# A change to a kernel

A Trainium2 kernel in raw Bass for eight cores. Each change is traced through the code before it is run; then its result is given, and at the end why.

## The inputs

From the reference program:

~~~python
D_MODEL = 1024
BATCH = 8
SEQ = 2048
DEPTH = 4
N_MIXERS = 3
N_A_LAYERS = (DEPTH + 2) // 3
N_B_LAYERS = (DEPTH + 1) // 3
N_C_LAYERS = DEPTH // 3
A_CHUNK = 128
A_GROUPS = 8
A_WIDTH = 3 * D_MODEL
A_GROUP_DIM = A_WIDTH // A_GROUPS
B_WIDTH = D_MODEL
B_WINDOWS = (2, 4, 8, 16)
B_GROUPS = len(B_WINDOWS)
B_GROUP_DIM = B_WIDTH // B_GROUPS
C_WIDTH = D_MODEL
C_KERNEL = 31
MLP_HIDDEN = 4 * D_MODEL
EPS = 1e-6
kernel_name = "interleaved_gmlp_pool_conformer_trunk"
def setup_inputs(seed: int = 0) -> dict:
    key = jax.random.key(seed)
    ks = iter(jax.random.split(key, 32))
    def nrm(shape, scale):
        return jax.random.normal(next(ks), shape, jnp.float32) * scale
    def gain(shape, noise=0.05):
        return 1.0 + nrm(shape, noise)
    na, nb, nc = N_A_LAYERS, N_B_LAYERS, N_C_LAYERS
    return {
        "x": nrm((BATCH, SEQ, D_MODEL), 1.0),
        "norm_mix": gain((DEPTH, D_MODEL)),
        "norm_mlp": gain((DEPTH, D_MODEL)),
        "norm_final": gain((D_MODEL,)),
        "a_w_in": nrm((na, D_MODEL, 2 * A_WIDTH), D_MODEL ** -0.5),
        "a_b_in": nrm((na, 2 * A_WIDTH), 0.01),
        "a_vn_g": gain((na, A_WIDTH)),
        "a_vn_b": nrm((na, A_WIDTH), 0.01),
        "a_w_s": nrm((na, A_GROUPS, A_CHUNK, A_CHUNK), A_CHUNK ** -0.5),
        "a_b_s": gain((na, A_GROUPS, A_CHUNK), 0.1),
        "a_w_out": nrm((na, A_WIDTH, D_MODEL), A_WIDTH ** -0.5),
        "b_w_in": nrm((nb, D_MODEL, B_WIDTH), D_MODEL ** -0.5),
        "b_w_grp": nrm((nb, B_GROUPS, B_GROUP_DIM, B_GROUP_DIM), B_GROUP_DIM ** -0.5),
        "b_b_grp": nrm((nb, B_GROUPS, B_GROUP_DIM), 0.01),
        "b_scale": gain((nb, B_WIDTH), 0.1),
        "b_w_out": nrm((nb, B_WIDTH, D_MODEL), B_WIDTH ** -0.5),
        "c_w_in": nrm((nc, D_MODEL, 2 * C_WIDTH), D_MODEL ** -0.5),
        "c_w_dw": nrm((nc, C_KERNEL, C_WIDTH), C_KERNEL ** -0.5),
        "c_b_dw": nrm((nc, C_WIDTH), 0.01),
        "c_ln_g": gain((nc, C_WIDTH)),
        "c_ln_b": nrm((nc, C_WIDTH), 0.01),
        "c_w_out": nrm((nc, C_WIDTH, D_MODEL), C_WIDTH ** -0.5),
        "m_w1": nrm((DEPTH, D_MODEL, MLP_HIDDEN), D_MODEL ** -0.5),
        "m_w2": nrm((DEPTH, MLP_HIDDEN, D_MODEL), MLP_HIDDEN ** -0.5),
    }
~~~

## The kernel

This version passes the check below. Parts that the changes do not touch are left out, as marked.

~~~python
import numpy as np
from contextlib import ExitStack
import concourse.bass as bass
import concourse.mybir as mybir
from concourse.bass_utils import run_bass_kernel_spmd
F32 = mybir.dt.float32
F32R = mybir.dt.float32r
BF16 = mybir.dt.bfloat16
AF = mybir.ActivationFunctionType
ALU = mybir.AluOpType
DSIZE = {F32: 4, F32R: 4, BF16: 2}
D = 1024
KC = 8
AW = 3072
ACJ = 24
# ... lines 16 to 24 left out
    def add(name, ncols):
        nonlocal n
        cols[name] = n
        n += ncols
# ... lines 29 to 32 left out
    for ia in range(2):
# ... lines 34 to 55 left out
    for ia in range(2):
# ... lines 57 to 66 left out
class Res:
    live = []
    def __init__(self, lo=None, hi=None):
        self.lo, self.hi = lo, hi
        self.w = set()
        self.r = set()
        self.subs = []
        self.dead = False
        if lo is not None:
            keep = []
            for o in Res.live:
                if o.lo < hi and lo < o.hi:
                    self.r |= o.used()
                    o.kill()
                    if o.lo < lo:
                        keep.append(Res._rest(o, o.lo, lo))
                    if o.hi > hi:
                        keep.append(Res._rest(o, hi, o.hi))
                else:
                    keep.append(o)
            keep.append(self)
            Res.live = keep
    def used(self):
        u = self.w | self.r
        for x in self.subs:
            u |= x.used()
        return u
    def kill(self):
        self.dead = True
        for x in self.subs:
            x.kill()
    @staticmethod
    def _rest(o, lo, hi):
        n = Res()
        n.lo, n.hi, n.r, n.dead = lo, hi, o.used(), True
        return n
    def split(self, n):
        l = []
        for _ in range(n):
            x = Res()
            x.w, x.r = set(self.w), self.used()
            l.append(x)
        self.subs += l
        return l
# ... lines 111 to 115 left out
class Bank(Res):
    def __init__(self):
        super().__init__()
        self.refs = []
        self.phys = None
    def v(self, f=lambda t: t[:]):
        return Lazy(self, f)
def _r(a):
    return a.get() if isinstance(a, Lazy) else a
def I(_method, *args, **kwargs):
    return lambda e: getattr(e, _method)(*[_r(a) for a in args], **{k: _r(v) for k, v in kwargs.items()})
# ... lines 127 to 133 left out
class Sched:
# ... lines 135 to 143 left out
    def dma_key(self, name):
        self.dma_keys.append(name)
        return name
    def op(self, eng, fns, rd=(), wr=(), cost=0.1, dma=None, nbytes=0, table=None, after=(), tag="", port=False, lat=None):
        if not isinstance(fns, (list, tuple)):
            fns = [fns]
        o = Op()
        o.i, o.eng, o.fns, o.cost, o.dma, o.nbytes, o.table, o.tag = len(self.ops), eng, fns, cost, dma, nbytes, table, tag
        o.lat = self.DMA_LAT if lat is None else lat
        o.port = port or (eng == "pool" and dma is None)
        deps = set(after)
        banks = []
        for r in rd:
            assert not r.dead, tag
            deps |= r.w
        for r in wr:
            assert not r.dead, tag
            deps |= r.used()
        for r in rd:
            r.r.add(o.i)
        for r in wr:
            r.w = {o.i}
            r.r = set()
            r.subs = []
        for r in list(rd) + list(wr):
            if isinstance(r, Bank) and r not in banks:
                banks.append(r)
                r.refs.append(o.i)
        deps.discard(o.i)
        o.deps, o.banks = deps, banks
        self.ops.append(o)
        return o.i
# ... lines 176 to 283 left out
    def emit(self, block, banks):
# ... lines 285 to 335 left out
        def play(eng):
            def body(e):
# ... lines 338 to 341 left out
                for lst, o in plan[eng]:
# ... lines 343 to 349 left out
                    o.fns[-1](e).then_inc(sems[o.pos], 1 if o.dma is None else 16)
# ... lines 351 to 363 left out
def c_pe(n, cols=512):
    return n * (cols * 0.4167 + 1.5) * 1e-3 if cols >= 256 else n * 0.06
def c_act(n=512):
    return 0.19 + n / 1250.0
def c_dve(n=512, mode=1):
    return 0.155 + n / (960.0 * mode)
def c_pool(n=512):
    return 0.2 + n / 470.0
NSLOT = 5
SLOT_ELEMS = 4096
NSQ = 3
KB = 1024
HT_OFF = 0
SM_OFF = 70 * KB
def build_program(S, layers, final):
    assert S % 512 == 0
    NT = S // 512
    nc = bass.Bass("TRN2", target_bir_lowering=False)
    es = ExitStack()
    Res.live = []
    sc = Sched(nc, es)
    kinds = sorted(set(l % 3 for l in layers))
    dram = {}
    def din(name, shape):
        dram[name] = nc.dram_tensor(name, list(shape), F32, kind="ExternalInput").ap()
    din("x", (NT, 128, KC, 512))
    din("pvec", (128, NPCOL))
    if 0 in kinds:
        din("a_w_in", (2, 12, 128, 4096))
# ... lines 393 to 399 stand in the diff
        din("b_w_out", (1, 2, 128, 4096))
    if 2 in kinds:
        assert S == 2048
        din("c_w_in", (1, 4, 128, 4096))
        din("c_taps", (1, 4, 128, 32 * 48))
        din("c_b_dw", (D,))
        din("c_w_out", (1, 2, 128, 4096))
        x_spill = nc.dram_tensor("x_spill", [NT, 128, 5, 512], F32, kind="Internal").ap()
    if layers:
        din("m_w1", (4, 16, 128, 2048))
        din("m_w2", (4, 16, 128, 2048))
    out_d = nc.dram_tensor("out", [NT, 128, KC, 512], F32, kind="ExternalOutput").ap()
    top = nc.sbuf_usable_end
    cur = [(nc.sbuf_base + 31) // 32 * 32]
    used = {}
    def place(name, shape, dt, off, nres):
        used[name] = used.get(name, 0) + 1
# ... lines 417 to 420 left out
    def pers(name, shape, dt, nres=1):
        t, rs, size = place(name, shape, dt, cur[0], nres)
# ... lines 423 to 425 left out
    xT, x_r = pers("xT", (128, KC, S), F32, KC * NT)
    x_part = {}
    def xr(kc, tt, cs=slice(0, 512)):
        return x_part[(kc, tt, cs.start)] if cs.stop - cs.start < 512 else x_r[kc * NT + tt]
    xs = lambda kc, tt: xT[:, kc, tt * 512:(tt + 1) * 512]
    ring = []
# ... lines 432 to 443 left out
    for i in range(NSQ):
        t, (r,) = pers(f"sq{i}", (128, 512), F32)
        sqb.append((t, nc.alloc_sbuf_tensor_at(f"sqr{i}", [128, 512], F32R, offset=r.lo), r))
    sacc, (sacc_r,) = pers("sacc", (128, 512), F32)
    acc1, (acc1_r,) = pers("acc", (128, 512), F32R)
    rsb = [pers(f"rs{i}", (128, 512), F32) for i in range(2)]
    Z0 = cur[0]
    def zone(name, shape, dt, off, nres=1):
        return place(name, shape, dt, Z0 + off, nres)[:2]
    def xzone(name, shape, dt, off, nres=1):
        assert off + int(np.prod(shape[1:])) * DSIZE[dt] <= 5 * 4 * S
        return place(name, shape, dt, X_OFF + 3 * 4 * S + off, nres)[:2]
    if layers:
        m_pre = nc.dram_tensor("m_pre", [2, 16, 128, 2048], BF16, kind="Internal").ap()
        pre_r = [[Res() for _ in range(16)] for _ in range(2)]
# ... lines 459 to 472 stand in the diff
        n = a * b // parts
        rs = r.split(parts) if parts > 1 else [r]
# ... lines 475 to 481 stand in the diff
        return sc.op("sp", I("dma_start", out=out, in_=in_), rd=rd, wr=wr, cost=0.06, dma=sc.dma_key(name),
                     nbytes=nbytes, after=after, tag=name)
    sp_dma("params", pv[:], dram["pvec"], wr=[pv_res], nbytes=128 * NPCOL * 4)
    first_x = []
    def load_x(tt, qs=range(4), after=()):
        for q in qs:
            o = sp_dma(f"x{tt}_{q}", xT[:, 2 * q:2 * q + 2, tt * 512:(tt + 1) * 512], dram["x"][tt, :, 2 * q:2 * q + 2, :],
                       wr=[xr(2 * q, tt), xr(2 * q + 1, tt)], nbytes=128 * 4096, after=after)
            first_x.append(o)
    load_x(0)
    if not layers or layers[0] % 3:
        for tt in range(1, NT):
# ... lines 494 to 507 left out
    def sum_squares(tt, acc, acc_r, eng="pool", after=(), cs=slice(0, 512), order=range(KC), run=None):
# ... lines 509 to 526 left out
    def warm(n, after=()):
        bk = Bank()
        sc.op("pe", [MM(bk.v(lambda t: t[:, 0:128]), sel[:], sel[:], True, True) for _ in range(n)], rd=[sel_res], wr=[bk], cost=c_pe(n, 128),
              after=after, tag="warm")
    def rms(tt, dst=None, mode="pool", cs=slice(0, 512), after=()):
# ... lines 532 to 535 left out
        bk = Bank()
        n = cs.stop - cs.start
        if mode == "pe" and n == 128:
            for kc in range(0, KC, 2):
                _, sq, sq_r = next_sq()
# ... lines 541 to 549 left out
        if mode == "pe":
            for kc in range(KC):
                _, sq, sq_r = next_sq()
# ... lines 553 to 569 left out
    def rmsnorm_steps(tt, gcol, hT, hr, mode="pool", rs=None, after=(), order=range(KC)):
        rs, rs_r = rs or rms(tt, None, mode, after=after)
        yield
        for k, kc in enumerate(order):
            sc.op("dve", I("scalar_tensor_tensor", out=hT[:, kc, :], in0=xs(kc, tt),
                           scalar=pv[:, gcol + kc:gcol + kc + 1], in1=rs, op0=ALU.mult, op1=ALU.mult),
                  rd=[xr(kc, tt), rs_r, pv_res], wr=[hr[kc]], cost=c_dve(), port=True, tag="hT")
            if k % 2:
                yield
    def run_all(steps):
        for _ in steps or ():
            pass
    def rmsnorm(*args, **kwargs):
        run_all(rmsnorm_steps(*args, **kwargs))
    def add_to_x(dc, tt, bk, cs=slice(0, 512)):
        sc.op("dve", I("tensor_tensor", out=xs(dc, tt)[:, cs], in0=bk.v(lambda t, cs=cs: t[:, cs]), in1=xs(dc, tt)[:, cs], op=ALU.add),
              rd=[bk], wr=[xr(dc, tt, cs)], cost=c_dve(cs.stop - cs.start), tag="xadd")
    def add_both(dc, tt, bk):
        out = xT[:, dc, tt * 512:(tt + 2) * 512].rearrange("p (a c) -> p a c", a=2)
        sc.op("dve", I("tensor_tensor", out=out, in0=bk.v(lambda t: t[:].unsqueeze(1).broadcast_to([128, 2, 512])), in1=out, op=ALU.add),
              rd=[bk], wr=[xr(dc, tt), xr(dc, tt + 1)], cost=c_dve(1024), tag="xadd")
    def add_pool(dc, tt, bk, tmp):
        t, r = tmp
        sc.op("act", I("activation", out=t, in_=bk.v(), func=AF.Copy), rd=[bk], wr=[r], cost=c_act(), tag="xcopy")
        sc.op("pool", I("tensor_tensor", out=xs(dc, tt), in0=xs(dc, tt), in1=t, op=ALU.add), rd=[r], wr=[xr(dc, tt)], cost=c_pool(),
              port=True, tag="xaddp")
# ... lines 596 to 607 stand in the diff
        h, hn, rst, A = {}, {}, {}, {}
        first = [True]
        pn = [22]
        rsx_ = []
        H = {}
# ... lines 613 to 619 stand in the diff
            t, (r,) = zone("m_t", (128, 512), BF16, off)
            return t, r
        def prep(tt, mode):
            if raw_first and tt < 2:
                h[tt] = mix_h4(tt)
                hT, hr = h[tt]
                for kc in range(KC):
                    scale_x(kc, tt, gcol, hT[:, kc, :], [hr[kc]], "act")
                rst[tt] = rms(tt, None, mode)
                yield
                hn[tt] = mix_h4(tt + 2)
            else:
                if tt == 2:
                    rsx_.append(zone("m_rsx", (128, 512), F32, POOL_OFF + POOL_N * KB))
                rs = rms(tt, (rsx_[0][0][:], rsx_[0][1][0]) if tt >= 2 else None, mode, after=hold if tt == 1 else ())
# ... lines 635 to 649 stand in the diff
                                 cost=0.75, dma=key, nbytes=512 * 2048, tag="load", lat=LOAD_LAT)
            w_ops.append(last_load[0])
            return (t,) + views(t, r)
        def load_pre(kind, idx):
            t, r, key = take_slot()
            v, vr = views(t, r)
            sc.op("pool", I("dma_start", out=t[:, 512:2048], in_=dram["m_w%d" % (kind + 1)][l, idx, :, 512:2048], max_dma_last_dim=8192),
                  wr=[vr[k] for k in QUADS[1:4]], cost=0.75, dma=key, nbytes=512 * 1536, tag="load", lat=LOAD_LAT)
# ... lines 658 to 669 stand in the diff
                      wr=[pre_r[kind][idx]], cost=0.06, dma=st_key[slot_of(t)], nbytes=256 * 2048, tag="keep", lat=LOAD_LAT)
        def square(bk, p, b, i, k):
            a, ar = A[(p, b, i, k)] = tile()
            sc.op("act", I("activation", out=a[:], in_=bk.v(), func=AF.Square), rd=[bk], wr=[ar], cost=c_act(), tag="sqr")
        def relu(bk):
            sc.op("act", I("activation", out=bk.v(), in_=bk.v(), func=AF.Relu), wr=[bk], cost=c_act(), tag="relu")
        def G1(p, b, i):
            if p:
                G1s(p, b, i)
                return
            t_, v, vr = load_raw("m_w1", b * 4 + i)
            if b:
                h.update(hn)
                hn.clear()
                rst.clear()
            w = four(v)
# ... lines 686 to 718 left out
        def G1s(p, b, i):
            w, wr_ = load_pre(0, b * 4 + i)
            a, f, e, g = Bank(), Bank(), Bank(), Bank()
            def prod(bk, hk, wk, start):
                mm = MM if start else MORE
                sc.op("pe", [mm(bk.v(), w[wk][:, k, :], H[hk][0][:, k, :], start and k == 0, k == 3) for k in range(4)],
                      rd=[wr_[wk]] + H[hk][1], wr=[bk], cost=c_pe(4), tag="W1")
# ... lines 726 to 757 left out
        def G2(p, b, d):
# ... lines 759 to 761 left out
            if p:
                w, wr_ = load_pre(1, b * 4 + d)
            else:
                t_, v, wr_ = load_raw("m_w2", b * 4 + d)
# ... lines 766 to 770 left out
            def prod(bk, ak, wk, start, outs):
                mm = MM if start else MORE
                ts = [A[(p, b, i, ak)] for i in range(H_BLK)]
                sc.op("pe", [mm(bk.v(), w[wk][:, i, :], ts[i][0][:], start and i == 0, i == H_BLK - 1) for i in range(H_BLK)],
                      rd=[wr_[wk]] + [r for _, r in ts], wr=[bk], cost=c_pe(4), tag="W2")
                if len(outs) == 2:
                    add_both(*x12, bk)
                elif relief and ak in relief:
                    xn[0] += 1
                    add_pool(*outs[0], bk, xtemp[xn[0] % len(xtemp)])
                else:
                    add_to_x(*outs[0], bk)
# ... lines 783 to 789 left out
        def plain_block(p, b):
            ws = [load_raw("m_w2", b * 4 + d)[1:] for d in range(4)]
            ws = [(four(v), r) for v, r in ws]
            for t in range(2):
                tt = 2 * p + t
                parts = ((0, 512),)
                if t:
                    parts = ((0, 256), (256, 384), (384, 512))
                    for dc in range(KC):
                        rs = xr(dc, tt).split(3)
                        x_part.update(((dc, tt, c[0]), r) for c, r in zip(parts, rs))
                for p0, p1 in parts:
                    cs = slice(p0, p1)
                    for dc in range(KC):
                        bk = Bank()
                        w, wr_ = ws[dc % 4]
                        for n in range(2):
                            wk = f"W{n + 1}{dc // 4 + 1}"
# ... lines 808 to 827 left out
        early = [prep(tt, "dve" if raw_first and tt == 0 else "pool") for tt in range(2)]
# ... lines 829 to 835 left out
        for tt in hn:
            hT, hr = hn[tt]
            rs, rs_r = rst[tt]
            for kc in range(KC):
# ... lines 840 to 845 left out
                else:
                    sc.op("dve", I("scalar_tensor_tensor", out=hT[:, kc, :], in0=xs(kc, tt), scalar=pv[:, gcol + kc:gcol + kc + 1],
                                   in1=rs, op0=ALU.mult, op1=ALU.mult), rd=[xr(kc, tt), rs_r, pv_res], wr=[hr[kc]], cost=c_dve(),
                          port=True, tag="hT")
# ... lines 850 to 881 left out
        while work:
            step()
        if not last and nxt:
            for tt in (2, 3):
                run_all(nxt.after_steps(tt))
                run_all(nxt.late_steps(tt))
    def mix_h4(tt):
        return zone(f"mh{tt}", (128, KC, 512), BF16, 8 * KB * tt, KC)
    hall = nc.alloc_sbuf_tensor_at("hall", [128, KC, S], BF16, offset=Z0)
    def mix_hall(tt):
        return hall[:, :, tt * 512:(tt + 1) * 512], [Res(Z0 + kc * 2 * S + tt * 1024, Z0 + kc * 2 * S + tt * 1024 + 1024) for kc in range(KC)]
    class MixA:
# ... lines 894 to 904 stand in the diff
                yield
        def after_steps(self, tt):
            if tt == 0:
                self.h[tt] = mix_h(tt)
                yield from rmsnorm_steps(tt, self.gcol, *self.h[tt], rs=self.rs0)
        def late_steps(self, tt):
            return ()
        def setup(self, off, after=()):
            ia = self.ia
# ... lines 914 to 916 left out
            wsr = nc.alloc_sbuf_tensor_at(f"a_wsr{ia}", [128, 8, 128], F32R, offset=ws_r.lo)
            bs, (bs_r,) = zone("a_bs", (128, 8, 128), F32, off + 4 * KB)
            sp_dma(f"a_ws{ia}", ws[:], dram["a_w_sT"][ia], wr=[ws_r], nbytes=128 * 4096, after=after)
            sp_dma(f"a_bs{ia}", bs[:], dram["a_b_s"][ia].partition_broadcast(128), wr=[bs_r], nbytes=128 * 4096, after=after)
# ... lines 921 to 933 left out
        def body(self, first, early, hold):
            ia, h = self.ia, self.h
            v, v_r = zone("a_v", (128, 4, AW), BF16, 22 * KB, 24)
# ... lines 937 to 939 left out
            UOFF = 46 * KB
# ... lines 941 to 944 left out
            def vr(tt, c, vp):
# ... lines 946 to 953 left out
            late_u = [None]
            if first:
# ... lines 956 to 958 left out
                sc.op("pool", I("dma_start", out=brow[0:1, :], in_=dram["a_bv"][ia:ia + 1, :], max_dma_last_dim=8192), wr=[br_r], cost=0.75,
                      dma=sc.dma_key("a_brow"), nbytes=4 * AW, tag="bv")
# ... lines 961 to 990 left out
            def load_v(vp, parts=1, after=()):
                return load_w("a_w_in", ia, 6 + vp, (8, 512), after=after, parts=parts) + (parts,)
            def V(tt, vp, slot):
                hT, hr = raw.get(tt) or h[tt]
                wv, wvr, parts = slot
                bks = [Bank() for c in range(4)]
                for q in range(parts):
                    ks = range(q * KC // parts, (q + 1) * KC // parts)
                    for c in range(4):
                        sc.op("pe", [MM(bks[c].v(), hT[:, kc, c * 128:(c + 1) * 128], wv[:, kc, :], kc == 0, kc == KC - 1)
                                     for kc in ks], rd=[wvr[q] if parts > 1 else wvr] + [hr[kc] for kc in ks], wr=[bks[c]],
                              cost=c_pe(len(ks)), tag="V")
                for c in range(4):
                    bk = bks[c]
                    bs = bvb[:, vp * 512:(vp + 1) * 512]
                    if tt in raw:
                        sc.op("dve", I("scalar_tensor_tensor", out=bk.v(), in0=bk.v(), scalar=r4[:, tt, c, 0:1], in1=bs,
                                       op0=ALU.mult, op1=ALU.add), rd=[bv_r[vp], r4_r[tt]], wr=[bk], cost=c_dve(), tag="vbias")
                    else:
                        sc.op("dve", I("tensor_tensor", out=bk.v(), in0=bk.v(), in1=bs, op=ALU.add),
                              rd=[bv_r[vp]], wr=[bk], cost=c_dve(), tag="vbias")
                    sc.op("act", I("activation", out=vs(tt, c, vp, 0, 512), in_=bk.v(), func=AF.Gelu_apprx_tanh),
                          rd=[bk], wr=[vr(tt, c, vp)], cost=c_act(), table="gelu", tag="gelu")
                    sc.op("dve", I("bn_stats", out=st[:, tt % 2, c, vp, :], in_=vs(tt, c, vp, 0, 512)),
                          rd=[vr(tt, c, vp)], wr=[st_r[tt % 2 * 24 + c * 6 + vp]], cost=c_dve(), tag="bn")
# ... lines 1016 to 1038 left out
            def SP(tt, cj):
# ... lines 1040 to 1047 left out
                sc.op("dve", I("scalar_tensor_tensor", out=v4, in0=v4, scalar=pv[:, self.vgcol + cj:self.vgcol + cj + 1],
                               in1=Sm[:, cj:cj + 1, :].broadcast_to([128, 4, 128]), op0=ALU.mult, op1=ALU.add),
                      rd=[S_r[cj], pv_res], wr=[bk], cost=c_dve(560), tag="gate")
                sc.op("dve", I("tensor_tensor", out=uT[:, cj, :], in0=bk.v(), in1=uT[:, cj, :], op=ALU.mult),
                      rd=[bk], wr=[u_r[cj]], cost=c_dve(), tag="ug")
            def free_x(q):
                for kc in (2 * q, 2 * q + 1):
                    for t2 in range(2, NT):
                        x_r[kc * NT + t2] = Res(X_OFF + (kc * NT + t2) * 2048, X_OFF + (kc * NT + t2 + 1) * 2048)
            def USP(tt):
                lag = 3
                wu = wur = None
                for cj in range(ACJ + lag):
                    if cj < ACJ:
                        if cj % 4 == 0:
                            wu, wur = load_w("a_w_in", ia, cj // 4, (8, 512))
                            if first and max(pair, default=0) < tt + 1 < NT and tt not in pair and cj // 4 < 4:
                                load_x(tt + 1, (cj // 4,), [last_load[0]])
# ... lines 1066 to 1078 stand in the diff
                            wt, wr_ = sl[q // 2]
                            o = sc.op("pe", [MM(bk.v(), wt[:, cj % 12, dci * 128:(dci + 1) * 128], uT[:, cj, :], cj == 0, cj == ACJ - 1)
                                             for cj in range(q * 6, q * 6 + 6)], rd=[wr_] + u_r[q * 6:q * 6 + 6],
                                      wr=[bk], cost=c_pe(6), tag="WO")
                        add_to_x(dcp * 2 + dci, tt, bk)
                        if mid and dcp * 2 + dci == 2:
                            mid([o])
            if first:
                w0 = load_v(0, 4, [[]] + [first_x[q:q + 1] for q in range(3)])
                V(0, 0, w0)
            if pair:
                w1 = load_v(1, 2, [first_x[3:4]] * 2)
                load_x(1, after=w_ops[-2:-1])
                start_tile(1)
                V(0, 1, w1)
                V(1, 0, w0)
                V(1, 1, w1)
                for vp in range(2, 6):
                    w = load_v(vp, 1, first_x[-2:-1])
                    third.append(last_load[0])
                    V(0, vp, w)
                    if vp == 5:
                        ST(0)
                        norm_raw(0)
                    V(1, vp, w)
            elif first:
                for vp in range(1, 6):
                    V(0, vp, load_v(vp))
                    third.append(last_load[0])
                ST(0)
                norm_raw(0)
# ... lines 1110 to 1116 stand in the diff
                    uT, u_r = zone("a_uT", (128, ACJ, 512), BF16, UOFF, ACJ)
                if pair and tt == 0:
# ... lines 1119 to 1135 stand in the diff
            self.gcol = PCOLS[f"norm_mix{l}"]
            self.h = [None] * NT
            self.rs = {}
        def norm(self, tt):
            self.h[tt] = mix_h(tt)
            rmsnorm(tt, self.gcol, *self.h[tt], rs=self.rs.get(tt))
        def pre_steps(self, tt):
            self.rs[tt] = rms(tt)
            yield
        def after_steps(self, tt):
            if tt < 2:
                self.h[tt] = mix_h(tt)
                yield from rmsnorm_steps(tt, self.gcol, *self.h[tt], rs=self.rs[tt])
# ... lines 1149 to 1154 left out
        def setup(self, off):
# ... lines 1156 to 1160 left out
            wgs, wgs_r, _ = take_slot()
# ... lines 1162 to 1175 left out
            for hh in range(2):
                w_, wr_ = wo[hh]
# ... lines 1178 to 1185 left out
            for hh in range(2):
                w_, wr_ = wo[hh]
                for j in range(4):
                    dc = hh * 4 + j
# ... lines 1190 to 1193 left out
        def body(self, first, early, hold):
            W = self.W
# ... lines 1196 to 1211 left out
            def S1(tt):
                hT, hr = h[tt]
                for hh in range(2):
                    w_, wr_ = load_w("b_w_in", 0, hh, (8, 512))
# ... lines 1216 to 1261 left out
            def S2(tt):
                for dc in range(KC):
                    bk = Bank()
                    hh = dc // 4
# ... lines 1266 to 1294 left out
    class MixC:
# ... lines 1296 to 1303 left out
        def pre_steps(self, tt):
            run, (run_r,) = rsb[tt]
            self.pre[tt] = (run, run_r)
            for k, kc in enumerate(KORDER[:-1]):
                sq, sq_r = (run, run_r) if k == 0 else next_sq()[::2]
                sc.op("act", I("activation", out=sq[:], in_=xs(kc, tt), func=AF.Square), rd=[xr(kc, tt)], wr=[sq_r], cost=c_act(), tag="sq")
                if k:
                    sc.op("pool", I("tensor_tensor", out=run[:], in0=run[:], in1=sq[:], op=ALU.add), rd=[sq_r], wr=[run_r], cost=c_pool(),
                          port=True, tag="sqadd")
                if k % 2:
                    yield
        def after_steps(self, tt):
# ... lines 1316 to 1321 left out
            sp_dma(f"spill{tt}", x_spill[tt], xT[:, 3:8, tt * 512:(tt + 1) * 512], rd=[xr(kc, tt) for kc in range(3, 8)],
                   nbytes=128 * 5 * 2048)
# ... lines 1324 to 1339 left out
        def body(self, first, early, hold):
# ... lines 1341 to 1364 left out
            ub = []
# ... lines 1366 to 1401 left out
            early = []
# ... lines 1403 to 1438 left out
            def conv(i, k, b, T_, yt, yt_r):
# ... lines 1440 to 1448 left out
                last_pe[0] = sc.op("pe", fns, rd=[tr, yr], wr=[bk], cost=c_pe(12, 128), tag="conv")
                Q, first_c, _ = stages[i]
                c1 = k * 64 + b * 32
                c0 = c1 - first_c
                u, u_r = ub[i]
                cut = ((0, 4), (4, 16)) if i == len(stages) - 1 else ((0, 16),)
                for p0, p1 in cut:
                    sc.op("dve", I("tensor_tensor", out=u[:, p0:p1, c0:c0 + 32],
                                   in0=bk.v(lambda t_, p0=p0, p1=p1: t_[:].rearrange("p (c q) -> p q c", q=16)[:, p0:p1, :]),
                                   in1=bdw[0][0][:, Q * 256 + c1:Q * 256 + c1 + 32].unsqueeze(1).broadcast_to([128, p1 - p0, 32]),
                                   op=ALU.add), rd=[bk] + bdw[0][1], wr=[u_r[c0 // 32 * len(cut) + (p0 > 0)]], cost=c_dve(32 * (p1 - p0)), tag="cu")
            def ur(i, q):
                u_r = ub[i][1]
                return u_r[q >= 4::2] if i == len(stages) - 1 else u_r
            def bn(i, q):
# ... lines 1464 to 1469 stand in the diff
            cms = {}
            built = {}
            def build(i, j):
                Q = stages[i][0]
                built[(i, j)] = taps(*units[i][j], *cms[Q], "dve" if j % 4 == 3 or i > 2 and j % 2 else "pool")
            for i, (Q, c0, nc_) in enumerate(stages):
                if c0 == 0:
                    w, wr_ = load_w("c_w_in", 0, Q, (8, 512))
                    cm, cm_r = load_w("c_taps", 0, Q, (1, 1536))
                    cms[Q] = (cm[:, 0, :], cm_r)
                if i == 1:
                    yt, yt_r = xregion()
                if i:
                    pQ, pc, pn = stages[i - 1]
                    transp(range(pc // 64, (pc + pn) // 64), y[min(pQ, 1)][0], y[min(pQ, 1)][1][pc // 64:(pc + pn) // 64], yt, yt_r)
                    if pn == 256:
                        u, (u_r,) = zone(f"c_u{pQ}", (128, 16, 256), F32, U_OFF[pQ] * KB, 1)
                        ub.append((u, u_r.split(8)))
# ... lines 1488 to 1497 stand in the diff
                    pu = units[i - 1]
                    for j in range(len(pu)):
                        at.setdefault(2 + j // 2 * 3, []).append(j)
# ... lines 1501 to 1506 stand in the diff
                        conv(i - 1, *pu[j], built[(i - 1, j)], yt, yt_r)
                    if 0 < i < 4 and s >= 16 - n_bn:
                        m = 16 // n_bn
                        for q in range(m * (s - 16 + n_bn), m * (s - 15 + n_bn)):
                            bn(i - 1, q)
            for j in range(2):
                build(4, j)
            transp((3,), y[1][0], y[1][1][3:4], yt, yt_r, halves=True)
            sc.op("act", I("activation", out=rr[:, 0:1], in_=rr[:, 0:1], func=AF.Silu), rd=[yt_r[3][0]], wr=[rr_r], cost=0.2, table="silu", tag="touch")
            wo = [load_w("c_w_out", 0, hh, (8, 512)) for hh in range(2)]
# ... lines 1517 to 1519 left out
            u, (u_r,) = zone("c_u3b", (128, 16, 64), F32, U_OFF[3] * KB, 1)
            ub.append((u, u_r.split(4)))
# ... lines 1522 to 1533 left out
            for i in range(2):
                t, r, _ = take_slot()
# ... lines 1536 to 1547 left out
            def normed(qg, Q):
                z, z_r = zb[qg % 2]
                zt_, zt_r = zt[qg % 2]
                for q4 in range(4):
                    q = qg * 4 + q4
                    for i in (Q,) if Q < 3 else (3, 4):
                        _, c0, n = stages[i]
                        o = z[:, q4, Q * 256 + c0:Q * 256 + c0 + n]
                        u, u_r = ub[i][0], ur(i, q)
# ... lines 1557 to 1573 left out
            def cwo(qg, dc, bk, k0, k1):
                w, wr_ = wo[dc // 4]
# ... lines 1576 to 1584 left out
            for Q in range(4):
                normed(0, Q)
                for kc in (2 * Q, 2 * Q + 1):
                    for dc in range(5):
                        cwo(0, dc, bks[dc], kc, kc + 1)
            stats(1)
            for dc in range(5):
                cadd(0, dc, bks[dc])
            for qg in range(4):
                if qg + 1 < 4:
                    for Q in range(4):
                        normed(qg + 1, Q)
                    if qg + 2 < 4:
                        stats(qg + 2)
                for dc in range(0 if qg else 5, KC):
                    bk = Bank()
# ... lines 1601 to 1607 stand in the diff
    sc.dma_key("out")
    def store(tt, cs=slice(0, 512)):
        n = cs.stop - cs.start
        rs = None
        if final:
            rs = rms(tt, None, "pe" if n == 128 else "dve" if tt == NT - 2 else "pool", cs)
        parts = n < 512
        if final and parts:
            for kc in range(KC):
                scale = pv[:, gain_f + kc:gain_f + kc + 1]
                sc.op("act", I("activation", out=xs(kc, tt)[:, cs], in_=xs(kc, tt)[:, cs], func=AF.Copy, scale=scale), rd=[pv_res],
                      wr=[xr(kc, tt, cs)], cost=c_act(n), tag="xg")
# ... lines 1620 to 1645 left out
        for tt in range(NT):
# ... lines 1647 to 1655 left out
def tiles(w, rows, cols):
    L, K, N = w.shape
    w = w.reshape(L, K // (128 * rows), rows, 128, N // cols, cols).transpose(0, 4, 1, 3, 2, 5)
    return w.reshape(L, -1, 128, rows * cols)
def in_maps_for(inp, x_shards, layers, final):
    f = lambda k: np.asarray(inp[k], dtype=np.float32)
    kinds = set(l % 3 for l in layers)
    shared = {"pvec": build_pvec(inp)}
    if 0 in kinds:
        shared["a_w_in"] = tiles(f("a_w_in"), 8, 512)
# ... lines 1666 to 1672 stand in the diff
        shared["b_w_out"] = tiles(f("b_w_out"), 8, 512)
    if 2 in kinds:
        w = f("c_w_in").reshape(1, D, 2, 4, 256).transpose(0, 1, 3, 2, 4).reshape(1, D, 2 * D)
        shared["c_w_in"] = tiles(w, 8, 512)
        wdw = f("c_w_dw")[0]
        taps = np.zeros((16, 8, 128, 3, 16), dtype=np.float32)
        for s in range(16):
            for j in range(3):
                for q in range(16):
                    lag = 16 * j + q - s
                    if 0 <= lag < CK:
                        taps[s, :, :, j, q] = wdw[CK - 1 - lag].reshape(128, 8).T
        shared["c_taps"] = taps.reshape(1, 128, 4, 32 * 48).transpose(0, 2, 1, 3)
        shared["c_b_dw"] = f("c_b_dw")[0]
        shared["c_w_out"] = tiles(f("c_w_out"), 8, 512)
# ... lines 1688 to 1693 left out
    shared = {k: np.ascontiguousarray(v) for k, v in shared.items()}
# ... lines 1695 to 1702 left out
def kernel(**inputs):
    x = np.asarray(inputs["x"], dtype=np.float32)
    layers = [0, 1, 2, 3]
# ... lines 1706 to 1709 left out
~~~

## The check

Each version is built for the chip and then run in the instruction-level simulator with its race detector on. The run must end, and the outputs must be finite and agree with the reference within bounds. A version can fail by a data race, a semaphore race, a deadlock, NaN or inf, wrong values, a read of memory that it has not written, or a refusal by the build. The simulator fills memory that was never written with NaN and refuses most reads of bytes that still belong to an earlier tile.

## Change 1, to the kernel above

~~~diff
--- before.py
+++ after.py
@@ -393,7 +393,8 @@
         din("a_bv", (2, AW))
         din("a_w_sT", (2, 128, 8, 128))
         din("a_b_s", (2, 8, 128))
-        din("a_w_out", (2, 8, 128, 3072))
+        din("a_w_out", (1, 8, 128, 3072))
+        din("a_w_out7", (12, 128, 2048))
     if 1 in kinds:
         din("b_w_in", (1, 2, 128, 4096))
         din("b_w_grpT", (1, 1, 128, 2048))
@@ -459,14 +460,35 @@
         st_key = [sc.dma_key(f"st{i}") for i in range(NSLOT)]
         pre_key = [sc.dma_key(f"pre{i}") for i in range(NSLOT)]
         slot_of = lambda t: [q[0] for q in ring].index(t)
+    a_wp = nc.dram_tensor("a_wp", [4, 7, 128, 1536], BF16, kind="Internal").ap()
+    wp_r = [[Res() for _ in range(3)] for _ in range(4)]
+    lent = []
+    makes = []
+    def lend_slot():
+        lent.append(take_slot() + (sc.dma_key(f"unit{len(lent)}"), sc.dma_key(f"unit_out{len(lent)}")))
+    def next_unit(after):
+        if makes:
+            d, b = makes.pop(0)
+            lent.append(lent.pop(0))
+            t, r, _, key, out_key = lent[-1]
+            v, vr = views(t, r)
+            sc.op("pool", I("dma_start", out=t[:, 0:2048], in_=dram["a_w_out7"][d * 3 + b], max_dma_last_dim=8192), wr=[vr[k] for k in QUADS[:4]],
+                  cost=0.75, dma=key, nbytes=512 * 2048, after=after, tag="unit", lat=LOAD_LAT)
+            wsums(t, v, vr)
+            sc.op("sp", I("dma_start", out=a_wp[d, :, :, b * 512:(b + 1) * 512].rearrange("k p c -> p k c"),
+                          in_=t[:, 512:4096].rearrange("p (k c) -> p k c", k=7)), rd=[vr[k] for k in QUADS[1:]], wr=[wp_r[d][b]],
+                  cost=0.06, dma=out_key, nbytes=256 * 3584, tag="keep", lat=LOAD_LAT)
     banks = [es.enter_context(nc.psum_tensor(f"bank{i}", [128, 512], F32)) for i in range(8)]
+    LOAD_LAT = 5.0
     ring_n = [0]
     last_load = [None]
     w_ops = []
     def take_slot():
-        i = ring_n[0] % NSLOT
-        ring_n[0] += 1
-        return ring[i]
+        while True:
+            i = ring_n[0] % NSLOT
+            ring_n[0] += 1
+            if ring[i][0] not in [x[0] for x in lent]:
+                return ring[i]
     def load_w(name, idx, blk, view, after=(), parts=1):
         a, b = view
         t, r, key = take_slot()
@@ -475,7 +497,7 @@
         for i in range(parts):
             last_load[0] = sc.op("pool", I("dma_start", out=t[:, i * n:(i + 1) * n], in_=dram[name][idx, blk, :, i * n:(i + 1) * n],
                                            max_dma_last_dim=8192), wr=[rs[i]], cost=0.75,
-                                 dma=key if i == 0 else sc.dma_key(f"{name}_{idx}_{blk}_{i}"), nbytes=512 * n, after=after[i] if parts > 1 and after else after, tag="load")
+                                 dma=key if i == 0 else sc.dma_key(f"{name}_{idx}_{blk}_{i}_{ring_n[0]}"), nbytes=512 * n, after=after[i] if parts > 1 and after else after, tag="load")
             w_ops.append(last_load[0])
         return t[:, 0:a * b].rearrange("p (a b) -> p a b", a=a), rs if parts > 1 else r
     def sp_dma(name, out, in_, rd=(), wr=(), nbytes=0, after=()):
@@ -596,12 +618,27 @@
     def mix_h(i):
         return zone(f"hT{i}", (128, KC, 512), BF16, HT_OFF + 8 * KB * (i % 2), KC)
     H_BLK = 4
-    LOAD_LAT = 5.0
     RELIEF = ("A11", "A12")
     POOL_OFF = 32 * KB
     POOL_N = 53
     def c_fast(n=512):
         return 0.18 + n / 1900.0
+    QUADS = ("W12", "W11", "W21", "W22", "T1", "n3", "n2", "T4")
+    def comb(out, o_r, x, x_r, y, y_r, op, n=512):
+        rs = [r for l in (x_r, y_r) for r in l if r not in o_r]
+        sc.op("dve", I("tensor_tensor", out=out, in0=x, in1=y, op=op), rd=rs, wr=o_r,
+              cost=c_fast(n), port=True, tag="comb")
+    def views(t, r):
+        v = {k: t[:, j * 512:(j + 1) * 512] for j, k in enumerate(QUADS)}
+        return v, dict(zip(QUADS, r.split(8)))
+    def four(v):
+        return {k: v[k].rearrange("p (i c) -> p i c", i=4) for k in v}
+    def wsums(t, v, vr):
+        comb(v["T1"], [vr["T1"]], v["W12"], [vr["W12"]], v["W11"], [vr["W11"]], ALU.subtract)
+        comb(t[:, 2560:3584].rearrange("p (a c) -> p a c", a=2), [vr["n3"], vr["n2"]],
+             v["W22"].unsqueeze(1).broadcast_to([128, 2, 512]), [vr["W22"]],
+             t[:].rearrange("p (a b c) -> p a b c", a=2, b=4)[:, :, 0, :], [vr["W12"], vr["T1"]], ALU.add, 1024)
+        comb(v["T4"], [vr["T4"]], v["W21"], [vr["W21"]], v["n2"], [vr["n2"]], ALU.subtract)
     def mlp(l, nxt, last):
         gcol = PCOLS[f"norm_mlp{l}"]
         raw_first = l % 3 == 2
@@ -613,7 +650,6 @@
         h_off = HT_OFF + 16 * KB * raw_first
         sn, xn = [0], [0]
         xtemp = []
-        QUADS = ("W12", "W11", "W21", "W22", "T1", "n3", "n2", "T4")
         def tile():
             off = POOL_OFF + pn[0] % POOL_N * KB
             pn[0] += 1
@@ -635,15 +671,6 @@
                 yield
                 h[tt] = mix_h4(tt ^ 2 if raw_first else tt)
                 yield from rmsnorm_steps(tt, gcol, *h[tt], rs=rs)
-        def comb(out, o_r, x, x_r, y, y_r, op, n=512):
-            rs = [r for l in (x_r, y_r) for r in l if r not in o_r]
-            sc.op("dve", I("tensor_tensor", out=out, in0=x, in1=y, op=op), rd=rs, wr=o_r,
-                  cost=c_fast(n), port=True, tag="comb")
-        def views(t, r):
-            v = {k: t[:, j * 512:(j + 1) * 512] for j, k in enumerate(QUADS)}
-            return v, dict(zip(QUADS, r.split(8)))
-        def four(v):
-            return {k: v[k].rearrange("p (i c) -> p i c", i=4) for k in v}
         def load_raw(name, idx):
             t, r, key = take_slot()
             last_load[0] = sc.op("pool", I("dma_start", out=t[:, 0:2048], in_=dram[name][l, idx], max_dma_last_dim=8192), wr=[r],
@@ -658,12 +685,6 @@
             sc.op("pool", I("dma_start", out=t[:, 2048:4096], in_=m_pre[kind, idx], max_dma_last_dim=8192), rd=[pre_r[kind][idx]],
                   wr=[vr[k] for k in QUADS[4:]], cost=0.75, dma=pre_key[slot_of(t)], nbytes=256 * 2048, tag="pre", lat=LOAD_LAT)
             return four(v), vr
-        def wsums(t, v, vr):
-            comb(v["T1"], [vr["T1"]], v["W12"], [vr["W12"]], v["W11"], [vr["W11"]], ALU.subtract)
-            comb(t[:, 2560:3584].rearrange("p (a c) -> p a c", a=2), [vr["n3"], vr["n2"]],
-                 v["W22"].unsqueeze(1).broadcast_to([128, 2, 512]), [vr["W22"]],
-                 t[:].rearrange("p (a b c) -> p a b c", a=2, b=4)[:, :, 0, :], [vr["W12"], vr["T1"]], ALU.add, 1024)
-            comb(v["T4"], [vr["T4"]], v["W21"], [vr["W21"]], v["n2"], [vr["n2"]], ALU.subtract)
         def keep(kind, idx, t, vr):
             if not (last and kind and idx >= 12):
                 sc.op("sp", I("dma_start", out=m_pre[kind, idx], in_=t[:, 2048:4096]), rd=[vr[k] for k in QUADS[4:]],
@@ -894,11 +915,12 @@
         def __init__(self, l, ia):
             self.ia = ia
             self.gcol = PCOLS[f"norm_mix{l}"]
+            self.seven = 2 in layers and l > 2
             self.bucol, self.vgcol, self.vbcol = PCOLS[f"a_bu{ia}"], PCOLS[f"a_vng{ia}"], PCOLS[f"a_vnb{ia}"]
             self.h = [None] * NT
-        def norm(self, tt, after=(), mode="pool"):
+        def norm_steps(self, tt, after=(), mode="pool"):
             self.h[tt] = mix_h(tt)
-            rmsnorm(tt, self.gcol, *self.h[tt], mode=mode, after=after)
+            yield from rmsnorm_steps(tt, self.gcol, *self.h[tt], mode=mode, after=after)
         def pre_steps(self, tt):
             if tt == 0:
                 self.rs0 = rms(tt)
@@ -1066,13 +1088,76 @@
                         U_group(tt, cj, wu, wur)
                     if cj >= lag:
                         SP(tt, cj - lag)
+                        if self.seven and (cj - lag) % 8 == 7:
+                            usums((cj - lag) // 8)
                     if pair and tt == 1 and cj >= lag and (cj - lag) % 8 == 7:
                         q = (cj - lag) // 8
                         free_x(q)
                         load_x(2, (q,))
+            A = {}
+            def usums(b):
+                k = slice(8 * b, 8 * b + 4), slice(8 * b + 4, 8 * b + 8)
+                r = [[q.split(2) for q in u_r[x]] for x in k]
+                for t in range(2):
+                    for n in range(2):
+                        A[("A%d%d" % (t + 1, n + 1), b)] = uT[:, k[n], 256 * t:256 * t + 256], [q[t] for q in r[n]]
+                for c, o in enumerate(("S1", "m2", "n4")):
+                    A[(o, b)] = v[:, c, 1024 * b:1024 * b + 1024].rearrange("p (i c) -> p i c", i=4), v_r[c * 6 + 2 * b:c * 6 + 2 * b + 2]
+                A[("m3", b)] = A[("A21", b)]
+                for o, x, y in (("S1", "A21", "A22"), ("m2", "A11", "S1"), ("m3", "A21", "A11"), ("n4", "A12", "m2")):
+                    comb(A[(o, b)][0], A[(o, b)][1], *A[(x, b)], *A[(y, b)], ALU.subtract, 1024)
+            def WO7(tt, steps):
+                half = lambda t: t[:, 0:256]
+                place = [None, 0]
+                def piece(d, wk):
+                    j = place[1] % 2
+                    place[1] += 1
+                    if j == 0:
+                        t, r, key = take_slot()
+                        place[0] = t, r.split(2), key
+                    t, rs, key = place[0]
+                    o = sc.op("pool", I("dma_start", out=t[:, j * 1536:(j + 1) * 1536], in_=a_wp[d, QUADS.index(wk) - 1], max_dma_last_dim=8192),
+                              rd=wp_r[d], wr=[rs[j]], cost=0.75, dma=key, nbytes=256 * 1536, tag="load")
+                    w_ops.append(o)
+                    last_load[0] = o
+                    return t[:, j * 1536:(j + 1) * 1536].rearrange("p (b i c) -> p b i c", b=3, i=4), rs[j]
+                def prod(bk, ak, wk, start):
+                    w, wr_ = piece(d, wk)
+                    for b in range(3):
+                        x, x_r = A[(ak, b)]
+                        mm = MM if start else MORE
+                        sc.op("pe", [mm(bk.v(half), w[:, b, i, :], x[:, i, :], start and b + i == 0, b == 2 and i == 3) for i in range(4)],
+                              rd=[wr_] + x_r, wr=[bk], cost=c_pe(4, 256), tag="WO")
+                def add(bk, n, t):
+                    dc = d + 4 * n
+                    out = xs(dc, tt)[:, 256 * t:256 * t + 256] if t < 2 else xs(dc, tt).rearrange("p (a c) -> p a c", a=2)
+                    x = bk.v(half) if t < 2 else bk.v(lambda q: q[:, 0:256].unsqueeze(1).broadcast_to([128, 2, 256]))
+                    sc.op("dve", I("tensor_tensor", out=out, in0=x, in1=out, op=ALU.add), rd=[bk], wr=[xr(dc, tt)],
+                          cost=c_dve(256 if t < 2 else 512), tag="xadd")
+                for e in steps:
+                    next(e)
+                for d in range(4):
+                    a, f, e, g = Bank(), Bank(), Bank(), Bank()
+                    prod(a, "A11", "W11", True)
+                    add(a, 0, 0)
+                    prod(f, "A12", "W21", True)
+                    add(f, 0, 0)
+                    prod(e, "m3", "n3", True)
+                    add(e, 1, 1)
+                    prod(a, "m2", "n2", False)
+                    add(a, 0, 1)
+                    prod(g, "n4", "W22", True)
+                    add(g, 1, 0)
+                    prod(e, "A22", "T4", False)
+                    add(e, 0, 1)
+                    prod(a, "S1", "T1", False)
+                    add(a, 1, 2)
+                    if d == 2:
+                        for q in steps:
+                            run_all(q)
             def WO(tt, mid=None):
                 for dcp in range(4):
-                    sl = [load_w("a_w_out", ia, dcp * 2 + hh, (12, 256)) for hh in range(2)]
+                    sl = [load_w("a_w_out", 0, dcp * 2 + hh, (12, 256)) for hh in range(2)]
                     for dci in range(2):
                         bk = Bank()
                         for q in range(4):
@@ -1110,7 +1195,7 @@
             for tt in range(NT):
                 if not first or tt not in (pair or (0,)):
                     for vp in range(6):
-                        V(tt, vp, load_v(vp))
+                        V(tt, vp, load_v(vp, 2 if self.seven and tt and vp == 0 else 1))
                     ST(tt)
                 if tt == 0:
                     self.setup(UOFF, after=third[:1])
@@ -1119,17 +1204,22 @@
                     ST(1)
                 USP(tt)
                 mid = None
+                steps = []
                 if pair and tt == 0:
                     norm_raw(1)
                 elif pair and tt == 1:
                     load_x(2, (3,), after=last_sp)
-                    mid = lambda after: self.norm(2, after=after, mode="dve")
+                    mid = lambda after: run_all(self.norm_steps(2, after=after, mode="dve"))
                 elif tt + 1 < NT:
-                    self.norm(tt + 1, after=[late_u[0]])
+                    steps = [self.norm_steps(tt + 1, after=[late_u[0]])]
                 else:
-                    for e in early:
-                        run_all(e)
-                WO(tt, mid)
+                    steps = early
+                if self.seven:
+                    WO7(tt, steps)
+                else:
+                    for q in steps:
+                        run_all(q)
+                    WO(tt, mid)
     class MixB:
         W = 528
         def __init__(self, l):
@@ -1464,6 +1554,13 @@
                 sc.op("dve", I("bn_stats", out=st[:, q, i, :], in_=ub[i][0][:, q, :]), rd=ur(i, q), wr=[st_r[q]], cost=c_dve(stages[i][2]), tag="cbn")
             y[0] = zone("c_y0", (128, 32, 16, 8), BF16, 70 * KB, 4)
             U_OFF = (32, 54, 70, 0)
+            UNIT_AT = (2, 6, 10, 14), (2, 6, 10), (2,), (2, 10), ()
+            if 3 in layers:
+                makes.extend((d, b) for d in range(4) for b in range(3))
+                lend_slot()
+                lend_slot()
+                for _ in range(2):
+                    next_unit(())
             stages = [(0, 0, 256), (1, 0, 256), (2, 0, 256), (3, 0, 192), (3, 192, 64)]
             units = [[(k, b) for k in range(c0 // 64, (c0 + nc_) // 64) for b in range(2)] for Q, c0, nc_ in stages]
             yt = yt_r = None
@@ -1488,10 +1585,12 @@
                     else:
                         norm_bufs = [b[2] for b in sqb] + [sacc_r, acc1_r, rsb[0][1][0]]
                         assert all(a.hi == b.lo for a, b in zip(norm_bufs, norm_bufs[1:]))
-                        lent = Res()
+                        lent_r = Res()
                         for b in norm_bufs:
-                            lent.r |= b.used()
-                        ub.append((nc.alloc_sbuf_tensor_at("c_u3a", [128, 16, 192], F32, offset=norm_bufs[0].lo), lent.split(6)))
+                            lent_r.r |= b.used()
+                        ub.append((nc.alloc_sbuf_tensor_at("c_u3a", [128, 16, 192], F32, offset=norm_bufs[0].lo), lent_r.split(6)))
+                if i == 3 and lent:
+                    lent.pop(0)
                 yb, yr = y[min(Q, 1)]
                 at = {}
                 if i:
@@ -1501,6 +1600,8 @@
                 n_bn = 4
                 for s in range(16):
                     proj(Q, c0, nc_, s, w, wr_, yb, yr[c0 // 64:(c0 + nc_) // 64])
+                    if s in UNIT_AT[i]:
+                        next_unit(())
                     for j in at.get(s, ()):
                         if (i - 1, j) not in built:
                             build(i - 1, j)
@@ -1601,7 +1702,9 @@
                     cwo(qg, dc, bk, 0, KC)
                     cadd(qg, dc, bk)
             for b in norm_bufs:
-                b.r |= lent.used()
+                b.r |= lent_r.used()
+            assert not makes
+            lent.clear()
     for j in range(16):
         sc.op("pool", I("memset", invc[:, j:j + 1], 1.0 / (j + 1)), wr=[invc_r])
     gain_f = PCOLS["norm_final"]
@@ -1666,7 +1769,9 @@
         shared["a_bv"] = f("a_b_in")[:, AW:]
         shared["a_w_sT"] = f("a_w_s").transpose(0, 3, 1, 2)
         shared["a_b_s"] = f("a_b_s")
-        shared["a_w_out"] = tiles(f("a_w_out"), 12, 256)
+        shared["a_w_out"] = tiles(f("a_w_out")[:1], 12, 256)
+        w = f("a_w_out")[1].reshape(3, 2, 4, 128, 2, 4, 128).transpose(5, 0, 3, 1, 4, 2, 6)
+        shared["a_w_out7"] = w.reshape(12, 128, 4, 512)[:, :, [1, 0, 2, 3]].reshape(12, 128, 2048)
     if 1 in kinds:
         shared["b_w_in"] = tiles(f("b_w_in"), 8, 512)
         shared["b_w_grpT"] = tiles(f("b_w_grp").transpose(0, 1, 3, 2).reshape(1, D, 256), 8, 256)
~~~

### Trace

1. The diff, hunk by hunk.
 - DRAM: `a_w_out` shrinks to (1,8,128,3072); `a_w_out7` (12,128,2048) is added.
 - `a_wp` [4,7,128,1536] BF16, `wp_r`, `lent`, `makes`, `lend_slot` and `next_unit` are added; `take_slot` skips lent ring slots.
 - `load_w` part keys gain `ring_n[0]`.
 - `QUADS`, `comb`, `views`, `four` and `wsums` move out of `mlp`; `LOAD_LAT` moves up.
 - `MixA`: adds `seven`; `norm` becomes `norm_steps`; adds `usums` and `WO7`; `load_v` gets two parts for `vp == 0` of later tiles.
 - `MixC`: two lent slots, twelve units, `lent` renamed `lent_r`, one slot returned at `i == 3`, the rest cleared at the end.
 - Host: `a_w_out7` is packed.

2. Host layout. The reshape (3,2,4,128,2,4,128) gives axes b, row half, i, p, column half, d, c. Transposed and flattened, the four blocks are W11, W12, W21, W22, and `[1, 0, 2, 3]` puts them as W12, W11, W21, W22, which is `QUADS[:4]`. Row index cj = 8b + 4·half + i agrees with `k = slice(8 * b, 8 * b + 4), ...`. The packing matches its reader.

3. Is the algebra right? `wsums` gives T1 = W12−W11, n3 = W22+W12, n2 = W22+W12−W11, T4 = W21−n2. `usums` gives S1 = A21−A22, m2 = A11−A21+A22, m3 = A21−A11, n4 = A12−m2.
 - C21 = A11·W11 + m2·n2 + m3·n3 + A22·T4 reduces to A21·W11 + A22·W21.
 - C12 = A11·W11 + m2·n2 + S1·T1 + n4·W22 reduces to A11·W12 + A12·W22.
 - C22 = m3·n3 + A11·W11 + m2·n2 + S1·T1 reduces to A21·W12 + A22·W22.
 - C11 is A11·W11 + A12·W21.
 The `add(bk, n, t)` calls send each partial sum to just these places, with dc = d + 4n. The values close.

4. Storage of the sums. At b=0, `usums` runs after SP(7); S1, m2 and n4 go to `v[:, 0..2, 0:1024]`, claiming `v_r[c*6]` and `v_r[c*6+1]`. Those columns belong to cj 0..7, whose SP has been recorded. b=2 runs after SP(23) with columns 2048..3071. SP's read list is left out. m3 overwrites A21 in place after S1 has read it, and no later product names A21. The next tile's gelu writes `vr(tt, c, vp)`, whose `used()` should hold the WO7 reads. Splits of `u_r` are children of the parent, so the next write of `u_r[cj]` collects them. This closes as far as printed.

5. PSUM. Bank `a` takes twelve matmuls with a start only at `b + i == 0`, is read by add, then continues with `MORE`. Each add is a reader of the bank and each later `prod` a writer of it, so they alternate by dependency. The Trainium skill's PSUM page says that a matmul without `first_mm` adds where the bits are set; nothing clears bank `a` meanwhile, as f, e and g are separate Banks. Columns 0:256 only are read. Closed.

6. Lent slots in MixC. Three slots remain for w_i and cm_i. Trips: w0 in the first, cm0 second, w1 third, cm1 first, w2 second, cm2 third, w3 first, cm3 second. cm0 is overwritten by w2 after stage 1's builds; cm1 by w3 after stage 2's. Later `wo` plus two `take_slot` calls need four slots, and the pop at `i == 3` leaves four. Enough.

7. Unit count. Two at the start, then 4+3+1+2+0 = 10, total 12, so `assert not makes` holds. `next_unit` loads 2048 columns, sums, and stores blocks 512..4095 as seven pieces; `piece` reads index `QUADS.index(wk) - 1`, W11 at 0 and T4 at 6. Every piece waits on all three `wp_r[d]`, so written bytes precede reads. The unit keys are one per lent slot; the next load in that slot waits for the previous store through `views(t, r)` and `used()`, so one DMA per key is in flight. Closed.

8. Steps split. `norm_steps` yields after `rms`; `next(e)` runs once, and `run_all` at d == 2 finishes before the next tile's V. `early` generators write only `mh0`, `mh1` at 0..16 KB, apart from v (22..46) and uT (46..70). Closed. Left-out callers of `norm` cannot be checked.

9. The keys in `piece`. Even j: `t, r, key = take_slot()` and `place[0] = t, r.split(2), key`; odd j reuses `t, rs, key`. Both issue with `dma=key`, writing `rs[0]` and `rs[1]`. First trip, d=0: W11 goes to columns 0:1536 and W21 to 1536:3072 on the same key. Does anything order the second after the first completes? Its `deps` are `wp_r[0]` writers plus `rs[1].used()`, a copy made at the split, before the first DMA was recorded in `rs[0]`. So no. Both are on the pool queue and in flight together.

10. The waits. The W11 matmul reads `rs[0]` only, so it waits for that DMA's +16 on the key's semaphore, while the W21 DMA's per-engine increments can fill the same count. The Trainium skill's DMA page states this hazard: with two DMAs sharing a semaphore, the threshold can be met before the first has landed, and it asks for one semaphore per in-flight slot. Elsewhere the code avoids it: `load_w` gives parts i>0 a fresh `sc.dma_key`, and `load_pre` uses `key` and `pre_key`. The body of `emit` and the scheduling lines are left out, so an extra ordering of same-key DMAs there is not shown; `op` adds none.

11. Middle and last trips: 28 pieces per tile fill 14 slots in pairs, T1 for d=3 being the fourteenth slot's second half, so the pairing recurs throughout. Slot reuse itself is ordered by the ring Res, so only the pair within a slot is exposed.

12. Weighing: algebra, layout, ring and units close. The shared key in `piece` is the one open place, met on the first WO7 pair. The forecast is a semaphore race, tempered by the unseen scheduler lines.

Verdict before the run: it fails with a semaphore race (chance of passing: 36 in 100).

### Result

The version failed with a semaphore race.

~~~text
SemaphoreRace: PE (I-28771) waits for semaphore $109 D_ring4 >= 944, which can be met by Pool (I-2888) (incremented it to 944) and also by Pool (I-2889) (incremented it to 960): on hardware the wait may pass after either.
~~~

## Trying a fix

Steps 9 and 10 found it. Semaphore $109 `D_ring4` is the slot's `key` in `piece`: Pool I-2888 takes it to 944 and the unordered Pool I-2889 to 960, while PE I-28771 waits for 944. The odd half needs another key; `pre_key[slot_of(t)]` is one per slot.

~~~diff
--- before.py
+++ after.py
@@ -1117,4 +1117,6 @@
                         place[0] = t, r.split(2), key
                     t, rs, key = place[0]
+                    if j:
+                        key = pre_key[slot_of(t)]
                     o = sc.op("pool", I("dma_start", out=t[:, j * 1536:(j + 1) * 1536], in_=a_wp[d, QUADS.index(wk) - 1], max_dma_last_dim=8192),
                               rd=wp_r[d], wr=[rs[j]], cost=0.75, dma=key, nbytes=256 * 1536, tag="load")
~~~

Each half then counts on its own semaphore. Both halves depend on `r.used()` from the split, which comes after every earlier transfer and reader in that slot, `load_pre` transfers included, directly or through a later load, so each key has one transfer in flight. No semaphore is added, since `pre_key` exists for all five slots. The unit loads and stores already have separate keys. What remains open is a fault that the first race hid, or a rule in the left-out scheduler. Chance of passing: 85 in 100.

The patched version passed the check.

The run confirms that the second half's key was the fault and that the check found nothing further; the patched version was not run on a chip. The patch cures the fault: each half has its own count, no semaphore is added, and both transfers can still be in flight together. Nothing of the change is given up. The printed unit loads and stores already count apart. The left-out scheduler lines stay unseen, though the check ran them.

## Why change 1 failed

The deciding rule is in the message, and the Trainium skill's DMA page supports it: two DMAs in flight on one semaphore can fill the earlier one's wait with the later one's engine increments.

Before the change, `WO` filled each slot with one DMA from `load_w`, on that slot's `key`. A chip can be harmed too: the page reports stale partitions in one test program on trn2 from this arrangement.

The trace in hindsight. The forecast was right, by the right cause. Steps 9 and 10 decided it.

Step 8 is false in "write only `mh0`, `mh1`": `prep` first calls `rms(...)`, which also writes square and scale buffers; that does not bear on this fault.

The counts in steps 7 and 11 hold: twelve units, 28 pieces, 14 slot takes. Steps 4, 8 and 10 rested partly on left-out lines (SP's reads, callers of `norm`, `emit`). The result settles step 10's doubt: no hidden ordering of same-key DMAs protected the pair. The patched version passed, so the check raised nothing else.

To carry over. When one ring slot is filled by two DMAs into separately tracked halves, check that each half has its own completion semaphore, or that the second DMA is ordered after the first has landed or after the wait for it, or that every wait asks for the count of both.
